# A change to a kernel

A Trainium2 kernel in Tile. Each change is traced through the code before it is run; then its result is given, and at the end why.

## The inputs

From the reference program:

~~~python
D_MODEL = 1024
BATCH = 1
SEQ = 256
DEPTH = 2
N_A_LAYERS = DEPTH // 2
N_B_LAYERS = DEPTH - N_A_LAYERS
HEAD_DIM = 64
N_HEADS_A = D_MODEL // HEAD_DIM
WIDTH_A = N_HEADS_A * HEAD_DIM
DECAY_LORA = 64
ICLR_LORA = 64
N_HEADS_B = D_MODEL // HEAD_DIM
WIDTH_B = N_HEADS_B * HEAD_DIM
MOBA_BLOCK = 256
MOBA_TOPK = 3
QUERY_CHUNK = 16
ROPE_THETA = 500000.0
ROPE_DIM = HEAD_DIM // 4
RMS_EPS = 1e-6
GN_EPS = 64e-5
NEG = -1e30
kernel_name = "yoco_rwkv7_moba_hybrid"
_drawn_inputs = setup_inputs
def setup_inputs(seed: int = 0) -> dict:
    key = jax.random.key(seed)
    ks = jax.random.split(key, 24)
    D, NA, NB_ = D_MODEL, N_A_LAYERS, N_B_LAYERS
    in_a = 4 * WIDTH_A + DECAY_LORA + ICLR_LORA
    nrm = jax.random.normal
    return {
        "x": nrm(ks[0], (BATCH, SEQ, D), jnp.float32),
        "norm_a": 1.0 + 0.02 * nrm(ks[1], (NA, D), jnp.float32),
        "mu_a": jax.random.uniform(ks[2], (NA, 6, D), jnp.float32),
        "w_in_a": nrm(ks[3], (NA, D, in_a), jnp.float32) * D ** -0.5,
        "w0_a": jax.random.uniform(ks[4], (NA, D), jnp.float32, -5.0, 0.0),
        "w2_a": nrm(ks[5], (NA, DECAY_LORA, D), jnp.float32) * 0.5 * DECAY_LORA ** -0.5,
        "a0_a": 0.1 * nrm(ks[6], (NA, D), jnp.float32),
        "a2_a": nrm(ks[7], (NA, ICLR_LORA, D), jnp.float32) * 0.5 * ICLR_LORA ** -0.5,
        "kk_a": 0.85 + 0.05 * nrm(ks[8], (NA, D), jnp.float32),
        "ka_a": 1.0 + 0.05 * nrm(ks[9], (NA, D), jnp.float32),
        "rk_a": 0.1 * nrm(ks[10], (NA, N_HEADS_A, HEAD_DIM), jnp.float32),
        "gn_w_a": 1.0 + 0.02 * nrm(ks[11], (NA, D), jnp.float32),
        "gn_b_a": 0.02 * nrm(ks[12], (NA, D), jnp.float32),
        "w_out_a": nrm(ks[13], (NA, WIDTH_A, D), jnp.float32) * WIDTH_A ** -0.5,
        "norm_kv": 1.0 + 0.02 * nrm(ks[14], (D,), jnp.float32),
        "w_kv": nrm(ks[15], (D, 2 * WIDTH_B), jnp.float32) * D ** -0.5,
        "k_norm": 1.0 + 0.02 * nrm(ks[16], (HEAD_DIM,), jnp.float32),
        "norm_b": 1.0 + 0.02 * nrm(ks[17], (NB_, D), jnp.float32),
        "w_in_b": nrm(ks[18], (NB_, D, 2 * WIDTH_B), jnp.float32) * D ** -0.5,
        "q_norm_b": 1.0 + 0.02 * nrm(ks[19], (NB_, HEAD_DIM), jnp.float32),
        "w_out_b": nrm(ks[20], (NB_, WIDTH_B, D), jnp.float32) * WIDTH_B ** -0.5,
    }
def setup_inputs(seed=0):
    import zlib
    import numpy as np
    out = dict(_drawn_inputs(seed))
    spreads = {}
    factors = {'norm_a': 2.817,
     'w2_a': 4.331,
     'kk_a': 4.387,
     'gn_w_a': 6.696,
     'gn_b_a': 6.624,
     'norm_kv': 8.0,
     'k_norm': 8.0,
     'norm_b': 8.0,
     'q_norm_b': 8.0}
    for name, (base, spread) in spreads.items():
        noise = np.random.default_rng([zlib.crc32(name.encode()), seed]).standard_normal(out[name].shape)
        drawn = base * np.exp(spread * noise) if base else spread * noise
        out[name] = jnp.asarray(drawn.astype(out[name].dtype))
    for name, factor in factors.items():
        out[name] = (out[name] * factor).astype(out[name].dtype)
    return out
~~~

## The kernel

This version passes the check below. Parts that the changes do not touch are left out, as marked.

~~~python
import heapq
import math
from collections import deque
from contextlib import ExitStack
import concourse.bass as bass
import concourse.tile as tile
from concourse import mybir
from concourse._compat import with_exitstack
F32 = mybir.dt.float32
F32R = mybir.dt.float32r
AF = mybir.ActivationFunctionType
ALU = mybir.AluOpType
AX = mybir.AxisListType
P = 128
T = 256
NB = 2
D = 1024
KT = 8
H = 16
C = 64
EC = math.exp(-0.5)
RMS_EPS = 1e-6
GN_EPS = 64e-5
NEG = -1e30
C_ID, C_STRICT, C_INCL, C_NEG, C_COS, C_SIN, C_TH, C_TRI, C_END = 0, 128, 192, 256, 640, 672, 704, 706, 834
class Event:
    def __init__(self):
        self.done, self.waiters = None, []
class Op:
    def __init__(self, eng, us, emit, alt=None, table=None, columns=0.0, banks=()):
        self.eng, self.us, self.emit, self.alt, self.table = eng, us, emit, alt, table
        self.columns, self.banks = columns, banks
class Slots:
    def __init__(self, weave, places, make, urgent=False):
        self.weave, self.places, self.make, self.urgent = weave, list(places), make, urgent
        self.waiters, self.since, self.held = [], 0.0, {}
    def wait(self, prio, resume, n):
        self.weave.seq += 1
        self.waiters.append((prio if self.urgent else 0, self.weave.seq, resume, n))
        self.waiters.sort(key=lambda w: w[:2])
    def take(self, n):
        got = []
        for _ in range(max(n, 1)):
            place = self.places.pop(0)
            got.append(self.make(place))
            self.held[tensor_name(got[-1])] = place
        return got if n else got[0]
    def give(self, tile):
        self.places.append(self.held.pop(tensor_name(tile)))
        self.since = self.weave.now
        self.weave.grant(self)
def tensor_name(x):
    return tensor_name(x[0]) if isinstance(x, list) else x.tensor.name
class Weave:
    def __init__(self):
        self.now, self.seq, self.heap = 0.0, 0, []
        self.queue = {e: [] for e in ("PE", "V", "S", "G", "D")}
        self.until = dict.fromkeys(self.queue, 0.0)
        self.table, self.parts, self.banks, self.recent = None, 0, {}, deque()
    def at(self, t, f):
        self.seq += 1
        heapq.heappush(self.heap, (t, self.seq, f))
    def spawn(self, gen, prio):
        end, last, fresh = Event(), [None], [0.0]
        self.parts += 1
        def resume(value=None, waited=False):
            if waited:
                fresh[0] = self.now + LAT
            while True:
                try:
                    w = gen.send(value)
                except StopIteration:
                    self.parts -= 1
                    self.fire(end)
                    return
# ... lines 76 to 79 left out
                    def through(op):
                        left[0] -= 1
                        if not left[0]:
                            last[0] = op.eng if len(ops) == 1 else None
                            resume()
# ... lines 85 to 105 left out
    def grant(self, slots):
        while slots.waiters and len(slots.places) >= max(slots.waiters[0][3], 1):
            _, _, resume, n = slots.waiters.pop(0)
            taken = slots.take(n)
            self.at(self.now, lambda: resume(taken, True))
    def fire(self, event):
        event.done = self.now
        for resume in event.waiters:
            self.at(self.now, lambda resume=resume: resume(waited=True))
    def submit(self, op, prio, last, fresh, through):
        self.seq += 1
        for o in (op, op.alt) if op.alt else (op,):
            ready = max(fresh, self.now + (OWN[o.eng] if last == o.eng else LAT))
            self.queue[o.eng].append((prio, self.seq, ready, o, op, through))
            self.at(ready, lambda: None)
    def cooling(self):
        while self.recent and self.recent[0][0] < self.now - WINDOW:
            self.recent.popleft()
        return sum(c for _, c in self.recent) < KEEP
    def dispatch(self):
        for eng, queue in self.queue.items():
            while self.until[eng] <= self.now + 1e-9:
                best, cooling = None, eng == "PE" and self.cooling()
                for entry in queue:
                    prio, seq, ready, o, op, _ = entry
                    if ready > self.now + 1e-9 or any(self.others(eng, b) > self.now + 1e-9 for b in o.banks):
                        continue
                    if op.alt and o is op.alt and self.backlog(op, prio) + op.us < o.us + ALT:
# ... lines 134 to 152 left out
                self.until[eng] = self.now + us
                for b in o.banks:
                    self.banks[b] = eng, self.now + us + LAT
                    self.at(self.now + us + LAT, lambda: None)
                self.at(self.now + us, lambda: None)
                self.at(self.now + us + (2.0 if eng == "D" else 0.0), lambda o=o, f=through: f(o))
    def others(self, eng, bank):
        last, t = self.banks.get(bank, (eng, 0.0))
        return 0.0 if last == eng else t
    def backlog(self, op, prio):
        return max(0.0, self.until[op.eng] - self.now) + sum(x[3].us for x in self.queue[op.eng]
                                                             if x[4] is not op and (x[0], x[1]) < (prio, 1e9) and x[2] <= self.now + 1e-9)
    def run(self):
        while self.heap:
            self.now = self.heap[0][0]
            while self.heap and self.heap[0][0] <= self.now + 1e-9:
                heapq.heappop(self.heap)[2]()
            if not (self.heap and self.heap[0][0] <= self.now + 1e-9):
                self.dispatch()
        assert not self.parts, "parts that wait for what never comes"
def size(ap):
    return math.prod(ap.shape[1:])
def banks(*aps):
    return {x.tensor.name for x in aps if hasattr(x, "tensor") and x.tensor.name.startswith(("ps", "acc"))}
def lane(eng, obj, cost):
    class Lane:
        def __getattr__(self, name):
            def make(*a, **k):
                n = max(size(x) for x in list(a) + list(k.values()) if hasattr(x, "shape"))
                us, table = cost(name, n, a, k)
                return Op(eng, us, lambda: getattr(obj, name)(*a, **k), table=table, banks=banks(*a, *k.values()))
            return make
    return Lane()
def cost_v(name, n, a, k):
    fast = name in ("tensor_copy", "tensor_scalar") and not banks(*a, *k.values())
    pointer = name == "scalar_tensor_tensor" or name == "tensor_scalar" and hasattr(a[2], "shape")
    return 0.067 + n / (1910 if fast else 960) + (0.06 if pointer else 0.0), None
def cost_s(name, n, a, k):
    func = a[2]
    table = {AF.Exp: "exp", AF.Sigmoid: "sigmoid", AF.Silu: "silu"}.get(func)
    return 0.08 + n / 1200 + (0.09 if "accum_out" in k else 0.0), table
def cost_g(name, n, a, k):
    if k.get("op") == ALU.pow:
        return 0.29 + 0.175 * n, None
    return {"memset": 0.05 + 0.00082 * n, "tensor_scalar": 0.14 + 0.0034 * n}.get(name, 0.15 + 0.0021 * n), None
@with_exitstack
def yoco(ctx, tc, consts, x, norm_a, mu_a, w_in_a, w0_a, w2_a, a0_a, a2_a, kk_a, ka_a, rk_a,
         gn_w_a, gn_b_a, w_out_a, norm_kv, w_kv, k_norm, norm_b, w_in_b, q_norm_b, w_out_b, out, dbg=None):
    nc = tc.nc
    x2, out2 = x[0], out[0]
    cp = ctx.enter_context(tc.tile_pool(name="cp", bufs=1))
    up = ctx.enter_context(tc.tile_pool(name="up", bufs=1))
    pd = ctx.enter_context(tc.tile_pool(name="pd", bufs=4, space=bass.MemoryType.PSUM))
    ps = ctx.enter_context(tc.tile_pool(name="ps", bufs=4, space=bass.MemoryType.PSUM))
    ctx.enter_context(tc.manual_schedule())
    HB = [(n, b) for n in range(2) for b in range(NB)]
    weave = Weave()
    spawn = weave.spawn
    V, S, G = lane("V", nc.vector, cost_v), lane("S", nc.scalar, cost_s), lane("G", nc.gpsimd, cost_g)
    cnt = [0]
    def nm(s):
        cnt[0] += 1
        return f"{s}{cnt[0]}"
    def T_(tag, name, shape=(P, 512), dt=F32):
        return up.tile(list(shape), dt, name=nm(name), tag=tag, bufs=1)
    def keep(shape, name):
        return cp.tile(list(shape), F32, name=nm(name))
    def places(pool, tags, shape, dt=F32, urgent=False):
        return Slots(weave, tags, lambda tag: pool.tile(list(shape), dt, name=nm(tag + "_"), tag=tag, bufs=1), urgent)
    def pairs(names, n, shape, dt):
        return Slots(weave, range(n), lambda i: [up.tile(list(shape), dt, name=nm(s + "_"), tag=f"{s}{i}", bufs=1) for s in names])
    u2 = places(up, [f"u{i}" for i in range(N_U2)], (P, 512), urgent=URGENT[0])
    bank = places(ps, [f"ps{i}" for i in range(4)], (P, 512), urgent=URGENT[1])
    accs = places(pd, [f"acc{i}" for i in range(4)], (P, 512))
    raws = places(up, [f"raw{i}" for i in range(N_RAW)], (P, 2, 512))
    bvs = places(up, [f"bv{i}" for i in range(3)], (P, 512))
    prs = places(up, [f"bv{i}" for i in range(3)] + ["xw"], (P, 384))
    zs = pairs(("zhi", "zlo"), 4, (P, 4, T), F32R)
    his = pairs(("whi", "wlo"), 3, (P, 2, 512), F32R)
    def pe(*mms):
        return Op("PE", sum(m[0] for m in mms), lambda: [m[1]() for m in mms], columns=sum(m[2] for m in mms),
                  banks=set().union(*(m[3] for m in mms)))
    def mm(dst, l, r, us, **kw):
        return us, lambda: nc.tensor.matmul(dst, l, r, **kw), size(r) * (1 if l.dtype == F32R else 4) * l.shape[0] * size(l) / P / P, banks(dst)
    def tr(dst, src, idt):
        return 0.1085, lambda: nc.tensor.transpose(dst, src, idt), 256 * src.shape[0] / P, banks(dst)
    def tr4(pt, src):
        return pe(*(tr(pt[:, i * P:(i + 1) * P], src[:, i * P:(i + 1) * P], ident) for i in range(4)))
    def dma(*pairs):
        us = sum(max(0.475, math.prod(a.shape) * 4 / 360e3 * (2 if a.shape[-1] < 128 else 1)) for a, _ in pairs)
        return Op("D", us, lambda: [nc.sync.dma_start(a, b) for a, b in pairs])
    def either(a, b):
        a.alt = b
        return a
    def copy(dst, src, scale=1.0):
        s = S.activation(dst, src, AF.Copy, scale=scale)
        v = V.tensor_copy(dst, src) if scale == 1.0 else V.tensor_scalar(dst, src, scale, None, op0=ALU.mult)
        v.us = 0.067 + size(src) / 960
        return either(s, v) if s.us < v.us else either(v, s)
    def vg(name, *a, **k):
        return either(getattr(V, name)(*a, **k), getattr(G, name)(*a, **k))
    def split(src, hi, lo, us2=None):
        yield S.activation(hi, src, AF.Copy)
        yield vg("tensor_tensor", lo, src, hi.bitcast(F32), op=ALU.subtract)
    def dump(key, ap):
        if dbg is not None and key in dbg:
            nc.sync.dma_start(dbg[key], ap)
    def bc(ap, n):
        return ap.unsqueeze(2).to_broadcast([ap.shape[0], ap.shape[1], n])
    def hs(n):
        return slice(n * 512, (n + 1) * 512)
    def heads(t):
        return t.rearrange("p (h k) -> p h k", k=64)
    def v4(t):
        return t.rearrange("p (j q k) -> p j q k", q=2, k=64)
    ev = {}
    def event(key):
        return ev.setdefault(key, Event())
    def fire(key):
        weave.fire(event(key))
    half = keep((P, 8), "half")
    nc.gpsimd.memset(half, -0.5)
    warm = keep((P, 1), "warm")
    nc.scalar.activation(warm, half[:, 0:1], AF.Tanh)
    con = keep((P, C_TRI), "con")
    xb = {(n, b): T_(f"kk{n}{b}", "x") for n, b in HB}
    vrow, vrow2 = T_("tmp", "vrow", (56, P)), T_("z1", "vrow", (16, P))
    wl = T_("ab", "wl", (P, KT, 2, 64))
    def fetch(key, *pairs):
        yield dma(*pairs)
        fire(key)
    def fetch_first(b):
        for n in range(2):
            spawn(fetch(f"x{n}{b}", (xb[n, b], x2[b * P:(b + 1) * P, hs(n)])), -3)
    fetch_first(0)
    spawn(fetch("ident", (con[:, 0:128], consts[:, 0:128])), -3)
    spawn(fetch("vrow", (vrow[0:8], norm_a[0].rearrange("(a p) -> a p", p=P)),
                (vrow[8:56], mu_a[0].rearrange("i (a p) -> (i a) p", p=P))), -3)
    fetch_first(1)
    spawn(fetch("wl", *((wl[:, :, i, :], w_in_a[0, :, c:c + 64].rearrange("(a p) f -> p a f", p=P))
                        for i, c in enumerate((1024, 3136)))), -3)
    spawn(fetch("vrow2", (vrow2[0:8], norm_kv.rearrange("(a p) -> a p", p=P)),
                (vrow2[8:16], norm_b[0].rearrange("(a p) -> a p", p=P))), -1)
    def bvec(src, n):
        t = yield bvs
        yield dma((t, bass.AP(tensor=src.tensor, offset=src.offset + n * 512, ap=[[0, P], [1, 512]])))
        return t
    ident = con[:, C_ID:C_ID + 128]
    m_strict = con[:, C_STRICT:C_STRICT + 64]
    m_incl = con[:, C_INCL:C_INCL + 64]
    m_neg = con[:, C_NEG:C_NEG + 384]
    w_th = [con[:, C_TH + i:C_TH + i + 1] for i in range(2)]
    def rsqrt(t, scale, eps):
        yield G.tensor_scalar(t, t, scale, eps, op0=ALU.mult, op1=ALU.add)
        yield G.tensor_tensor(t, t, half[:, 0:t.shape[1]], op=ALU.pow)
    vT = keep((P, 72), "vT")
    tri_r = cp.tile([P, P], F32R, name="tri_r")
    na_T, nkv_T, nb_T = vT[:, 0:8], vT[:, 56:64], vT[:, 64:72]
    quarters, loaded = [], {}
    def quarter(wap, kq, col, wide=None):
        quarters.append((wap, kq, col, wide))
        return len(quarters) - 1
    def loads():
        for i, (wap, kq, col, wide) in enumerate(quarters):
            raw = yield raws
            spawn(load(i, raw, dma((raw, wap[kq * 256:(kq + 1) * 256, col:col + 512].rearrange("(a p) f -> p a f", p=P)))), -2.5 if i == 0 else 0)
    def load(i, raw, op):
        yield op
        loaded["raw", i] = raw
        fire(f"raw{i}")
    def splits():
        for i, (_, _, _, wide) in enumerate(quarters):
            if wide is None:
                hi, lo = yield his
            else:
                pair = yield zs
                hi, lo = (t.rearrange("p a t -> p (a t)").rearrange("p (k f) -> p k f", f=512) for t in pair)
            yield event(f"raw{i}")
            raw = loaded["raw", i]
            spawn(split_quarter(i, raw, hi, lo), PR["w" if i >= 4 else "first"])
    def split_quarter(i, raw, hi, lo):
        yield from split(raw, hi, lo)
        raws.give(raw)
        loaded[i] = hi, lo
        fire(f"w{i}")
    def drop(i):
        (his if quarters[i][3] is None else zs).give(loaded[i][0])
    def products(acc, z, kq, w):
        for k2 in range(2):
            kt = kq * 2 + k2
            yield pe(*(mm(acc, z(l, kt), w[r][:, k2, :], 0.2155, start=(kt == 0 and i == 0), stop=(kt == KT - 1 and i == 2))
                       for i, (l, r) in enumerate(((0, 1), (1, 0), (0, 0)))))
    jobs = []
    def dense(label, zget, wap, col, evac, gates, wide=False, order=None, used=None):
# ... lines 347 to 376 left out
    def dense_T(label, z, wap, col, evac, gates):
        ids = [quarter(wap, kq, col) for kq in range(4)]
        def job():
# ... lines 380 to 384 left out
            for kq in range(4):
                yield event(f"w{ids[kq]}")
                w = loaded[ids[kq]]
                for k2, i in ((k2, i) for k2 in range(2) for i in range(2)):
                    kt = kq * 2 + k2
                    yield pe(*(mm(acc[i][:, j * T:(j + 1) * T], w[r][:, k2, (i * 2 + j) * P:(i * 2 + j + 1) * P], z(l, kt), 0.1092,
                                  start=(kt == 0 and m == 0 and j == 0), stop=(kt == KT - 1 and m == 2), skip_group_check=True)
                               for j in range(2) for m, (l, r) in enumerate(((0, 1), (1, 0), (0, 0)))))
                drop(ids[kq])
            for i in range(2):
# ... lines 395 to 397 left out
    def dense2(zget, wap, evac, prio, gate=None):
        first = [(kq, n, quarter(wap, kq, n * 512)) for kq in range(2) for n in range(2)]
        order = [(n, kq) for n in range(2) for kq in (2, 3)] if gate else [(n, kq) for kq in (2, 3) for n in range(2)]
        second = {k: quarter(wap, k[1], k[0] * 512, i if gate and i < 2 else None) for i, k in enumerate(order)}
        def job():
            acc = {}
# ... lines 404 to 431 left out
    def dense_jobs():
        for job in jobs:
            yield from job()
    hT = [T_(f"h{q}", "hT", (P, 4, T + 1)) for q in range(2)]
    xxT = [T_(f"h{2 + q}", "xxT", (P, 4, T + 1)) for q in range(2)]
    sw, ia, eL, enL, dL, eLT = {}, {}, {}, {}, {}, {}
    kkh, k2, alpha, M1, M2, rho, rk_b = {}, {}, {}, {}, {}, {}, {}
    zmix, places_of, kab, w2x = {}, {}, {}, {}
    bon = [keep((P, H), "bon") for b in range(NB)]
    def norm_row(b):
        ssq = keep((P, 2), "ssq")
        for n in range(2):
            yield event(f"x{n}{b}")
            yield S.activation(T_(f"bk{b * 2 + n}", "sq"), xb[n, b], AF.Square, accum_out=ssq[:, n:n + 1])
        r = keep((P, 1), "rs")
        yield V.tensor_tensor(r, ssq[:, 0:1], ssq[:, 1:2], op=ALU.add)
        yield from rsqrt(r, 1.0 / D, RMS_EPS)
        return r
    def normed(b, q, r):
        bs = slice(b * P, (b + 1) * P)
        b1 = slice(b * P + 1, (b + 1) * P + 1)
        xn = T_(f"k2{q}{b}", "xn")
        yield V.tensor_scalar(xn, xb[q, b], r, None, op0=ALU.mult)
# ... lines 455 to 458 left out
        else:
            yield [S.activation(hT[q][:, i, b1], pt[:, i * P:(i + 1) * P], AF.Copy, scale=na_T[:, 4 + i:5 + i])
                   for i in range(4)]
        bank.give(pt)
# ... lines 463 to 467 left out
    def block(b):
        r = yield from norm_row(b)
        yield event("vT")
        for q in range(2):
            spawn(normed(b, q, r), 1 + b)
    def columns(rows, o):
        n = rows.shape[0]
        pv = yield bank
        yield pe(tr(pv[:, 0:n], rows, ident[0:n, 0:n]))
        yield V.tensor_copy(vT[:, o:o + n], pv[:, 0:n])
        bank.give(pv)
    def late_gains():
        yield event("vrow2")
        yield from columns(vrow2, 56)
        fire("gains")
    def start():
        yield event("vrow")
        yield event("ident")
        yield from columns(vrow, 0)
        fire("vT")
        yield event("wl")
        wm = T_("z0", "wm", (P, KT, 2, 64))
        spawn(lora(wm), 3)
        yield [vg("tensor_tensor", wm[:, :, which, :], wl[:, :, which, :], bc(vT[:, 8 + mi * 8:16 + mi * 8], 64), op=ALU.mult)
               for which, mi in enumerate((1, 4))]
        fire("wm")
    def small_loads():
        for n in range(2):
            for which, (w_, b_) in enumerate(((w2_a, w0_a), (a2_a, a0_a))):
                t = w2x[n, which] = T_(f"nbk{n}{which}", "w2x")
                spawn(fetch(f"w2x{n}{which}", (t[0:64, :], w_[0, :, hs(n)]), (t[64:65, :], b_[:, hs(n)])), -2)
        for key, src, n in (("ka0", ka_a, 0), ("kk0", kk_a, 0), ("ka1", ka_a, 1)):
            kab[key] = yield from bvec(src, n)
            fire(key)
        tri = T_("xw", "tri", (P, P))
        yield dma((tri, consts[:, C_TRI:C_END]))
        yield V.tensor_copy(tri_r, tri)
        fire("tri")
        yield dma((con[:, 128:C_TRI], consts[:, 128:C_TRI]))
    def mixed_split(key, i, after, prio):
        for e in after:
            yield event(e)
        halves = places_of[key] = []
        zmix[key] = lambda b: lambda part, kt: halves[kt // 4][part][:, kt % 4, b * P:(b + 1) * P]
        def piece(q, ts):
            z = yield u2
            n = ts.stop - ts.start
            z = z[:, 0:2 * n].rearrange("p (a t) -> p a t", t=n)
            for a in range(2):
                kt = q * 2 + a
                t1 = slice(ts.start + 1, ts.stop + 1)
                yield V.scalar_tensor_tensor(z[:, a, :], xxT[kt // 4][:, kt % 4, t1], vT[:, 8 + i * 8 + kt:9 + i * 8 + kt],
                                             hT[kt // 4][:, kt % 4, t1], op0=ALU.mult, op1=ALU.add)
# ... lines 521 to 525 left out
        if key in SINGLE:
            for _ in range(2):
                halves.append((yield zs))
            blocks_ = [slice(b * P, (b + 1) * P) for b in range(NB)]
            ends = []
            for b, ts in enumerate(blocks_):
                for q in range(2):
                    yield event(f"xx{b}{q}")
                    ends += [spawn(piece(q * 2 + a, ts), prio + b * 0.4 + (q * 2 + a) * 0.1) for a in range(2)]
        else:
            ends = []
            for q in range(4):
                if q % 2 == 0:
                    halves.append((yield zs))
                ends.append(spawn(piece(q, slice(0, T)), prio + q * 0.1))
        fire("at " + key)
        for e in ends:
            yield e
        fire("z" + key)
    def low_rank(b, wm, pl):
        for src, w, key in ((hT, wl, "hT"), (xxT, wm, "xx")):
            if w is wm:
                yield event("wm")
            for q in range(2):
                yield event(f"{key}{b}{q}")
                yield pe(*(mm(pl[:, 0:P], w[:, kt].rearrange("p u f -> p (u f)"),
                              src[q][:, kt % 4, b * P + 1:(b + 1) * P + 1], 0.214,
                              start=(w is wl and kt == 0), stop=(w is wm and kt == KT - 1)) for kt in range(q * 4, q * 4 + 4)))
        fire(f"lora{b}")
    def lora(wm):
        pls = []
        for b in range(NB):
            pls.append((yield bank))
        for b in range(NB):
            spawn(low_rank(b, wm, pls[b]), 3)
        for b in range(NB):
            yield event(f"lora{b}")
        tl = []
        for which in range(2):
            t = T_(f"bk{2 + which}", "tl", (65, T))
            yield G.memset(t[64:65, :], 1.0)
            for b in range(NB):
                yield S.activation(t[0:64, b * P:(b + 1) * P], pls[b][which * 64:which * 64 + 64, 0:P], (AF.Tanh, AF.Copy)[which])
            tl.append(t)
        for b in range(NB):
            bank.give(pls[b])
        def rate(n, b, which):
            dst, tag = ((sw, "sw"), (ia, "ia"))[which]
            t = T_(f"{tag}{n}{b}", tag)
            yield event(f"w2x{n}{which}")
            pu = yield bank
            yield pe(mm(pu, tl[which][:, b * P:(b + 1) * P], w2x[n, which][0:65, :], 0.853, start=True, stop=True))
            yield S.activation(t, pu, AF.Sigmoid)
            bank.give(pu)
            dst[n, b] = t
            fire(f"{tag}{n}{b}")
        for n in range(2):
            spawn(prep_k(n), 4 + n)
            spawn(decay(n), 3 + n)
        for n, b in HB:
            for which in range(2):
                spawn(rate(n, b, which), 3 + n * 0.5)
    def decay(n):
        yield event("tri")
        eLT[n] = keep((P, 4, 4), "eLT")
        for b in range(NB):
            spawn(cumulated(n, b), PR[f"cs{n}"])
    def cumulated(n, b):
        yield event(f"sw{n}{b}")
        pair = yield u2, 2
        parts = [t.bitcast(F32R) for t in pair]
        yield from split(sw[n, b], *parts)
        e1, e2, e3 = T_(f"eL{n}{b}", "eL"), T_(f"en{n}{b}", "enL"), sw[n, b]
        pc = yield bank
        yield pe(*(mm(pc, tri_r, t, 0.2155, start=i == 0, stop=i == 1) for i, t in enumerate(parts[::-1])))
        pe_ = yield bank
        yield pe(*(mm(pe_[:, j * 2:j * 2 + 2], t[:, j * P:(j + 1) * P], tri_r[:, 63:128:64], 0.055, start=i == 0, stop=i == 1)
                   for j in range(4) for i, t in enumerate(parts[::-1])))
        for _ in range(2):
            u2.give(pair[_])
        yield [S.activation(e1, pc, AF.Exp, scale=-EC), S.activation(e2, pc, AF.Exp, scale=EC),
               S.activation(eLT[n][:, :, 2 * b:2 * b + 2], pe_[:, 0:8].rearrange("p (j c) -> p j c", c=2), AF.Exp, scale=-EC)]
        bank.give(pc)
        bank.give(pe_)
        yield [V.memset(e3[0:1, :], 1.0), V.memset(e3[64:65, :], 1.0)]
        yield dma((e3[1:64, :], e1[0:63, :]), (e3[65:128, :], e1[64:127, :]))
        eL[n, b], enL[n, b], dL[n, b] = e1, e2, e3
        fire(f"decay{n}{b}")
    def prep_k(n):
        yield event(f"ka{n}")
        for b in range(NB):
            kkh[n, b] = T_(f"kk{n}{b}", "kkh")
            f = T_(f"k2{n}{b}", "k2")
            k2[n, b] = f
            yield event(f"ia{n}{b}")
            yield vg("tensor_scalar", f, ia[n, b], 1.0, None, op0=ALU.subtract)
            yield vg("tensor_tensor", f, f, kab[f"ka{n}"], op=ALU.mult)
            fire(f"prep{n}{b}")
        bvs.give(kab[f"ka{n}"])
        if n == 0:
            rk_b[0] = yield from bvec(rk_a, 0)
            fire("rk0")
    def evac_k(n):
        def f(b, acc):
            yield event(f"prep{n}{b}")
            yield event(f"kk{n}")
            yield [V.tensor_tensor(kkh[n, b], acc, kab[f"kk{n}"], op=ALU.mult),
                   V.scalar_tensor_tensor(k2[n, b], k2[n, b], 1.0, acc, op0=ALU.add, op1=ALU.mult)]
            accs.give(acc)
            fire(f"k{n}{b}")
            spawn(forms(n, b), PR[f"forms{n}"])
            if b == 1:
                yield event(f"k{n}0")
                bvs.give(kab[f"kk{n}"])
                if n == 0:
                    kab["kk1"] = yield from bvec(kk_a, 1)
                    fire("kk1")
                else:
                    rk_b[1] = yield from bvec(rk_a, 1)
                    fire("rk1")
        return f
    def forms(n, b):
        sq = yield u2
        yield S.activation(sq, kkh[n, b], AF.Square)
        nrm = keep((P, 8), "nrm")
        yield V.tensor_reduce(out=nrm, in_=heads(sq), op=ALU.add, axis=AX.X)
        u2.give(sq)
        yield V.tensor_scalar(nrm, nrm, 1e-24, None, op0=ALU.max)
        yield G.tensor_tensor(nrm, nrm, half, op=ALU.pow)
        kh = kkh[n, b]
        yield V.tensor_tensor(heads(kh), heads(kh), bc(nrm, 64), op=ALU.mult)
        yield event(f"decay{n}{b}")
        al, bt = dL[n, b], ia[n, b]
# ... lines 659 to 675 left out
        def f(b, acc):
            rho[n, b] = eL[n, b]
            yield event(f"decay{n}{b}")
            rt = yield u2
            yield [S.activation(rt, acc, AF.Copy), V.tensor_tensor(eL[n, b], acc, eL[n, b], op=ALU.mult)]
            accs.give(acc)
            fire(f"r{n}{b}")
            yield event(f"krk{n}{b}")
            yield vg("tensor_tensor", k2[n, b], rt, k2[n, b], op=ALU.mult)
            u2.give(rt)
            yield V.tensor_reduce(out=bon[b][:, n * 8:(n + 1) * 8], in_=heads(k2[n, b]), op=ALU.add, axis=AX.X)
            fire(f"bon{n}{b}")
        return f
    BK, WL, RR, NBK, AB, Z, uv = {}, {}, {}, {}, {}, {}, {}
    def transposed(n, b, qi):
# ... lines 691 to 695 left out
        for cc in range(2):
            c = 2 * b + cc
            if qi == 0:
                ops.append(copy(WL[n, c][0:64, 0], pv4[0:64, :, cc, :]))
                ops.append(copy(WL[n, c][64:128, 1], pv4[64:128, :, cc, :]))
            elif qi == 3:
                ops.append(copy(WL[n, c][:, 2], pv4[:, :, cc, :]))
            else:
                ops.append(copy(BK[n, c][:, :, qi - 1, :], pv4[:, :, cc, :]))
        yield ops
        bank.give(pt)
    def chunk_products(n, c):
        own = [slice(q * 64, q * 64 + 64) for q in range(2)]
        gs = yield bank, 2
        g = [t.rearrange("p (j x) -> p j x", j=4) for t in gs]
        yield pe(*(mm(g[q][:, j, :], BK[n, c][own[q], j, :, :].rearrange("p s t -> p (s t)"), WL[n, c][own[q], q:3:2 - q, j, :],
                      0.2155, start=True, stop=True) for j in range(4) for q in range(2)))
        ends = [spawn(chunk_out(n, c, q, g[q]), PR[f"G{n}"]) for q in range(2)]
        for e in ends:
            yield e
    def chunk_out(n, c, q, g):
        own = slice(q * 64, q * 64 + 64)
        oth = slice(64 - q * 64, 128 - q * 64)
        yield [S.activation(AB[n][own, c * 4:c * 4 + 4, :], g[own, :, 0:64], AF.Copy),
               V.tensor_tensor(WL[n, c][oth, q], g[oth, :, 0:64], m_strict[oth].unsqueeze(1).to_broadcast([64, 4, 64]),
                               op=ALU.mult),
               V.tensor_tensor(RR[n, c][:, q], g[:, :, 64:128], m_incl.unsqueeze(1).to_broadcast([P, 4, 64]), op=ALU.mult)]
        bank.give(g)
    def in_chunks(n, prio):
# ... lines 725 to 740 left out
        for c in range(3):
            b, cc = divmod(c, 2)
            t = NBK[n, c] = T_(f"nbk{n}{c}", "NBK", (P, 4, 2, 64))
            rows = slice(cc * 64, cc * 64 + 64)
            yield dma((t[0:64].rearrange("p j q k -> p (j q k)"), M1[n, b][rows, :]),
                      (t[64:128].rearrange("p j q k -> p (j q k)"), M2[n, b][rows, :]))
        fire(f"NBK{n}")
        for e in ends:
            yield e
        fire(f"G{n}")
    def view(t, off, *dims):
        return bass.AP(tensor=t.tensor, offset=t.offset + off, ap=[t.ap[0]] + [list(d) for d in dims])
    def inverse(n):
        A, tmp = AB[n], T_("tmp", "tmp")
        XF = T_("xa", "XF", (P, 16, 32))
        xw = T_("xw", "xw", (P, 2, 16, 16))
        XA, X, M = xw[:, 0], xw[:, 1], XF[:, 0:2]
        def contract(dst, neg, a_, x_, dims):
            m, strides = math.prod(dims), []
            for d in dims:
                m //= d
                strides.append([m, d])
            tv = view(tmp, 0, *strides)
            yield V.tensor_tensor(tv, a_, x_, op=ALU.mult)
            yield V.tensor_reduce(out=dst, in_=tv, op=ALU.add, axis=AX.X, negate=neg)
        def quads(t, o):
            return t[:, :, o:o + 32].rearrange("p m (u t) -> p t u m", u=2)
        yield [G.memset(X, 0.0)]
        yield [G.memset(bass.AP(tensor=X.tensor, offset=X.offset, ap=[X.ap[0], [17, 16]]), 1.0)]
        for qd in range(4):
            rows = slice(qd * 32, qd * 32 + 32)
            yield V.transpose(XF[rows], quads(A[rows], (qd % 2) * 32))
        yield V.tensor_scalar(XA, XF[:, :, 0:16], w_th[0], None, op0=ALU.mult)
        yield V.scalar_tensor_tensor(XA, XF[:, :, 16:32], w_th[1], XA, op0=ALU.mult, op1=ALU.add)
# ... lines 775 to 786 left out
        ZD, XN = zx[:, 0], zx[:, 1]
# ... lines 788 to 791 left out
        p3 = pq.rearrange("p (m t) -> p m t", t=32)
        yield [pe(*(mm(p3[r:r + 32, m, :], A[r:r + 16, m, r % 64:r % 64 + 32], XN[r:r + 16, m, :], 0.034, start=True,
                      stop=True, tile_position=(r, r)) for m in range(i, i + 4) for r in range(0, 128, 32)))
               for i in range(0, 16, 4)]
        QS = T_("qs", "QS", (P, 16, 32))
        yield [copy(QS, p3), G.memset(Zn, 0.0)]
        bank.give(pq)
        pz = yield bank
        p3 = pz[:, 0:256].rearrange("p (m t) -> p m t", t=16)
        yield [pe(*(mm(p3[r:r + 32, m, :], QS[r:r + 32, m, :], ZD[r:r + 32, m, 16:32], 0.034, start=True, stop=True,
                      tile_position=(r, r)) for m in range(i, i + 4) for r in range(0, 128, 32)))
               for i in range(0, 16, 4)]
        yield V.tensor_tensor(ZD[:, :, 16:32], ZD[:, :, 16:32], p3, op=ALU.subtract)
        bank.give(pz)
        yield V.transpose(XN, ZD)
        tops = [(q, m, slice(q * 64, q * 64 + 32), slice(q * 64 + 32, q * 64 + 64)) for m in range(16) for q in range(2)]
        pq = yield bank
        p3 = pq.rearrange("p (m t) -> p m t", t=32)
        yield [pe(*(mm(p3[bot, m, :], A[top, m, 32:64], XN[top, m, :], 0.0415, start=True, stop=True,
                      tile_position=(q * 64, q * 64 + 32)) for q, m, top, bot in tops[i:i + 8]))
               for i in range(0, 32, 8)]
        fire(f"A{n}")
        QS = T_("qs", "QS", (P, 16, 32))
        yield [S.activation(QS[32:64], p3[32:64], AF.Copy), V.tensor_copy(QS[96:128], p3[96:128])]
        bank.give(pq)
        def spread(qd):
            rows, o = slice(qd * 32, qd * 32 + 32), (qd % 2) * 32
            yield either(V.tensor_copy(Zn[rows, :, o:o + 32], ZD[rows]), S.activation(Zn[rows, :, o:o + 32], ZD[rows], AF.Copy))
        ends = [spawn(spread(qd), PR[f"inv{n}"]) for qd in range(4)]
        pz = yield bank
        p3 = pz.rearrange("p (m t) -> p m t", t=32)
        yield [pe(*(mm(p3[top, m, :], QS[bot, m, :], ZD[bot, m, :], 0.0415, start=True, stop=True,
                      tile_position=(q * 64 + 32, q * 64)) for q, m, top, bot in tops[i:i + 8]))
               for i in range(0, 32, 8)]
        yield [S.activation(Zn[0:32, :, 32:64], p3[0:32], AF.Copy, scale=-1.0),
               V.tensor_scalar(Zn[64:96, :, 32:64], p3[64:96], -1.0, None, op0=ALU.mult)]
        bank.give(pz)
# ... lines 829 to 833 left out
    def evac_v(n):
        def f(b, acc):
# ... lines 836 to 840 left out
            vt = vn[n, b] = T_(f"ia{n}{b}", "vn")
            yield copy(vt, acc)
            accs.give(acc)
            mv = keep((P, 8), "mv")
# ... lines 845 to 847 left out
            for cc in range(2):
                rows = slice(cc * 64, cc * 64 + 64)
                yield [vg("tensor_tensor", uv[n, 2 * b + cc][64 - q * 64:128 - q * 64, q], v4(vt)[rows, :, q, :],
                          m4[rows, :, q, :], op=ALU.add) for q in range(2)]
                fire(f"v{n}{2 * b + cc}")
        return f
    def evac_g(n):
        def f(b, acc):
            yield event(f"NBK{n}")
            t = T_(f"kk{n}{b}", "sg")
            sg[n, b] = t
            yield S.activation(t, acc, AF.Silu)
            accs.give(acc)
            spawn(bonus(n, b), PR[f"bonus{n}"])
        return f
    def load_gains():
        yield event("rk1")
        for n in range(2):
            gnb_b[n] = yield from bvec(gn_b_a, n)
            gnw_b[n] = yield from bvec(gn_w_a, n)
            fire(f"gn{n}")
# ... lines 869 to 882 left out
    def recurrence(n, c):
        b, cc = divmod(c, 2)
        rows = slice(cc * 64, cc * 64 + 64)
        yield event(f"v{n}{c}")
        t, wl_ = uv[n, c], WL[n, c]
        own = [slice(q * 64, q * 64 + 64) for q in range(2)]
        j3 = lambda ap: ap[:, 0:256].rearrange("p (j k) -> p j k", k=64)
        jq = [(j, q) for j in range(4) for q in range(2)]
        if c < 3:
# ... lines 892 to 894 left out
        pw = j3(pw_)
        yield pe(*(mm(pw[own[q], j, :], wl_[own[1 - q] if c == 0 else slice(0, 128), q, j, :],
                      t[own[1 - q] if c == 0 else slice(0, 128), q, j, :], 0.088, start=True, stop=True) for j, q in jq))
        ws_ = yield u2
        ws = j3(ws_)
# ... lines 900 to 903 left out
        pu = j3(pu_)
        yield pe(*(mm(pu[own[q], j, :], Z[n][own[q], c * 4 + j, :], ws[own[q], j, :], 0.088, start=True, stop=True)
                   for j, q in jq))
        u2.give(ws_)
        yield early
        yield [S.activation(t[0:64, 0], pu[0:64], AF.Copy, scale=-1.0),
               V.tensor_scalar(t[64:128, 1], pu[64:128], -1.0, None, op0=ALU.mult)]
        bank.give(pu_)
        fire(f"U{n}{c}")
        if c < 3:
            yield pe(*(mm(st[own[q], j, :], NBK[n, c][:, j, q, :], t[:, q, j, :], 0.088, start=(c == 0), stop=True,
                          skip_group_check=True) for j, q in jq))
            yield event(f"v{n}{c + 1}")
            yield [V.tensor_tensor(uv[n, c + 1][own[q], q], st[own[q]],
                                   eLT[n][own[q], :, c].unsqueeze(2).to_broadcast([64, 4, 64]), op=ALU.mult) for q in range(2)]
            bank.give(pst)
    def from_state(n, c, st):
        t = uv[n, c]
        own = [slice(q * 64, q * 64 + 64) for q in range(2)]
        if st is not None:
            yield pe(*(mm(st[own[q]].rearrange("p j k -> p (j k)"), ident[own[q], own[q]],
                          t[own[q], q].rearrange("p j k -> p (j k)"), 0.22, start=True, stop=False, skip_group_check=True)
                       for q in range(2)))
        early = Event()
        spawn(chunk_y(n, c, early), PR[f"y{n}"])
        yield early
    def chunk_y(n, c, early):
        b, cc = divmod(c, 2)
        rows = slice(cc * 64, cc * 64 + 64)
        t, wl_ = uv[n, c], WL[n, c]
        own = [slice(q * 64, q * 64 + 64) for q in range(2)]
        jq = [(j, q) for j in range(4) for q in range(2)]
        if c > 0:
            py_ = yield bank
            py = py_[:, 0:256].rearrange("p (j k) -> p j k", k=64)
            yield pe(*(mm(py[own[q], j, :], wl_[own[q], 2, j, :], t[own[q], q, j, :], 0.088, start=(j == 0), stop=False,
                          skip_group_check=True) for j, q in jq))
        weave.fire(early)
        yield event(f"U{n}{c}")
        if c == 0:
            py_ = yield bank
            py = py_[:, 0:256].rearrange("p (j k) -> p j k", k=64)
        yield pe(*(mm(py[own[q], j, :], RR[n, c][:, q, j, :], t[:, q, j, :], 0.088, start=(c == 0), stop=True,
                      skip_group_check=True) for j, q in jq))
        if cc == 0:
            yn[n, b] = T_(f"en{n}{b}", "yn")
        y4 = v4(yn[n, b])[rows]
        yield [copy(y4[:, :, q, :], py[own[q]]) for q in range(2)]
        bank.give(py_)
        fire(f"y{n}{c}")
        if cc:
            yield event(f"y{n}{c - 1}")
            spawn(group_norm(n, b), PR[f"gn{n}"])
    def transpose_split(src, hi, lo):
        pt = yield bank
        yield tr4(pt, src)
        p3 = pt.rearrange("p (a t) -> p a t", t=P)
        yield S.activation(hi, p3, AF.Copy)
        yield V.tensor_tensor(lo, p3, hi.bitcast(F32), op=ALU.subtract)
        bank.give(pt)
    zo, zo_pair = {}, {}
    def places_zo():
        yield event("at g")
        for n in range(2):
            zo_pair[n] = yield zs
            fire(f"at zo{n}")
# ... lines 970 to 975 left out
        yield V.tensor_reduce(out=vr, in_=heads(sq), op=ALU.add, axis=AX.X)
# ... lines 977 to 979 left out
        yield V.tensor_tensor(y, y, sg[n, b], op=ALU.mult)
        yield pw_
        yield V.tensor_tensor(heads(y), heads(y), bc(vr, 64), op=ALU.mult)
        yield V.tensor_tensor(y, y, vn[n, b], op=ALU.add)
# ... lines 984 to 987 left out
    def chain(n):
        if n:
            for e in ("G0", "NBK0", "zg"):
                yield event(e)
        yield event(f"alpha{n}0")
        yield spawn(in_chunks(n, PR[f"T{n}"]), PR[f"T{n}"])
        yield spawn(inverse(n), PR[f"inv{n}"])
        for c in range(4):
            yield from recurrence(n, c)
        for c in range(4):
            yield event(f"y{n}{c}")
        fire(f"rec{n}")
    def zmix_of(key):
        return lambda b: zmix[key](b)
    uses = {}
    def used(key):
        def f(kq):
            uses[key, kq // 2] = uses.get((key, kq // 2), 0) + 1
            if uses[key, kq // 2] == 4:
                zs.give(places_of[key][kq // 2])
        return f
    for i, label in enumerate(ORDER_A):
        key, n = label[0], int(label[1])
        col = {"k": 1088, "r": 0, "v": 2112, "g": 3200}[key] + n * 512
# ... lines 1012 to 1014 left out
    def load_x1():
        yield event("rec0")
        for n, b in HB:
            x1[n, b] = T_(f"w{n * 2 + b}", "x1")
            yield dma((x1[n, b], x2[b * P:(b + 1) * P, hs(n)]))
        fire("x1")
# ... lines 1021 to 1023 left out
    ZT = [f"{a}0{b}" for a in ("sw", "ia", "eL", "kk") for b in range(2)]
    def evac_x1(n, b, acc):
        yield event("x1")
        t = x1[n, b]
        yield V.tensor_tensor(t, acc, t, op=ALU.add)
# ... lines 1029 to 1045 left out
        bank.give(pt)
    def split1(z, parts, key):
        yield from split(z, *parts)
        u2.give(z)
        fire(key)
    def squares(n, b):
        s_ = yield u2
        yield S.activation(s_, x1[n, b], AF.Square, accum_out=ssq1[b][:, n:n + 1])
        u2.give(s_)
        fire(f"ssq{n}{b}")
        if n == 1:
            yield event(f"ssq0{b}")
            yield V.tensor_tensor(rs1[b], ssq1[b][:, 0:1], ssq1[b][:, 1:2], op=ALU.add)
            yield from rsqrt(rs1[b], 1.0 / D, RMS_EPS)
            fire(f"rs{b}")
    def blocks(d_):
        return lambda b: lambda part, kt: d_[kt // 4, b][part][:, kt % 4, :]
    dense2(blocks(zo), w_out_a[0], evac_x1, PR["x1"], lambda n, b: f"zo{n}{b}")
    rt_ = keep((P, 2, NB, 2, 16), "rot")
    gT = keep((P, 2), "gT")
    def tables():
# ... lines 1067 to 1069 left out
        g2 = g_[:, 128:384].rearrange("p (w i k) -> p w i k", w=2, i=2)
        yield dma(*((gqk[:, w, :], bass.AP(tensor=s_.tensor, offset=s_.offset, ap=[[0, P], [1, 64]]))
                    for w, s_ in enumerate((k_norm, q_norm_b))))
        for w in range(2):
            cs_ = con[:, C_COS:C_COS + 64].rearrange("p (s b k) -> p b s k", s=2, b=2)
# ... lines 1075 to 1083 left out
        pg = yield bank
        yield pe(*(tr(pg[:, w * P:(w + 1) * P], g2[:, w].rearrange("p i k -> p (i k)"), ident) for w in range(2)))
        yield V.tensor_copy(gT, pg[:, 0:256:128])
        bank.give(pg)
# ... lines 1088 to 1090 left out
    def evac_qk(w, n):
        def f(b, acc):
# ... lines 1093 to 1096 left out
            sq = yield u2
            yield S.activation(sq, acc, AF.Square, scale=rs1[b])
            rs = keep((P, 8), "rsq")
            yield V.tensor_reduce(out=rs, in_=heads(sq), op=ALU.add, axis=AX.X)
# ... lines 1101 to 1117 left out
            yield S.activation(qkT[w, n][:, :, b * P:(b + 1) * P], pt.rearrange("p (a t) -> p a t", t=P), AF.Copy,
                               scale=gT[:, w:w + 1])
            bank.give(pt)
            fire(f"qk{w}{n}{b}")
        return f
    vB, sgT = {}, {}
    def evac_vB(n):
        def f(b, acc):
            yield event(f"rs{b}")
            vB[n, b] = T_(("sw", "eL")[n] + f"1{b}", "vB")
            yield S.activation(vB[n, b], acc, AF.Copy, scale=rs1[b])
            accs.give(acc)
            fire(f"vB{n}{b}")
        return f
    rsT = []
    def factors():
        pt = yield bank
        for b in range(NB):
            yield event(f"rs{b}")
            yield pe(tr(pt[:, b * P:(b + 1) * P], rs1[b].to_broadcast([P, P]), ident))
        rsT.append(T_("ia10", "rsT", (P, T)))
        yield V.tensor_copy(rsT[0], pt[:, 0:T])
        bank.give(pt)
        fire("rsT")
    def evac_gB(n):
        def f(i, acc):
            yield event("rsT")
            o = yield u2
            o3 = o.rearrange("p (j t) -> p j t", j=2)
            yield V.tensor_tensor(o3, acc.rearrange("p (j t) -> p j t", j=2), rsT[0].unsqueeze(1).to_broadcast([P, 2, T]), op=ALU.mult)
            accs.give(acc)
            sgT[n, i] = T_(f"bk{n * 2 + i}", "sgT", (P, 2, T))
            yield S.activation(sgT[n, i], o3, AF.Silu)
            u2.give(o)
            fire(f"sg{n}{i}")
        return f
# ... lines 1154 to 1156 left out
    def scores(n, j):
        pr = yield prs, 2
        sc = yield bank, 2
        own = [slice(q * 64, q * 64 + 64) for q in range(2)]
        kT, qT = qkT[0, n], qkT[1, n]
        yield pe(*(mm(sc[q][:, 0:128], qT[own[q], j, 0:P], kT[own[q], j, 0:P], 0.2155, start=True, stop=True) for q in range(2)),
                 *(mm(sc[q][:, 128:384], qT[own[q], j, P:T], kT[own[q], j, :], 0.43, start=True, stop=True) for q in range(2)))
        for q in range(2):
            spawn(softmax(n * 8 + j * 2 + q, sc[q], pr[q]), PR["soft"])
    def softmax(h, sc, pr):
        parts = [(slice(0, 128), slice(2 * h, 2 * h + 1)), (slice(128, 384), slice(2 * h + 1, 2 * h + 2))]
        yield V.tensor_tensor(pr, sc[:, 0:384], m_neg, op=ALU.add)
        bank.give(sc)
        yield [V.tensor_reduce(out=mxs[:, o], in_=pr[:, c], op=ALU.max, axis=AX.X, negate=True) for c, o in parts]
        yield [S.activation(pr[:, c], pr[:, c], AF.Exp, bias=mxs[:, o], accum_out=rsum[:, o]) for c, o in parts]
        r2 = rsum[:, 2 * h:2 * h + 2]
        yield V.reciprocal(r2, r2)
        yield [either(V.tensor_scalar(pr[:, c], pr[:, c], rsum[:, o], None, op0=ALU.mult),
                      S.activation(pr[:, c], pr[:, c], AF.Copy, scale=rsum[:, o])) for c, o in parts]
        place = yield pts
        pt = yield bank
# ... lines 1178 to 1212 left out
    def attention(n):
        for w in range(2):
            for b in range(NB):
                yield event(f"qk{w}{n}{b}")
        for j in range(4):
            if j % 2 == 0:
                spawn(values(n, j // 2), PR["values"])
            spawn(scores(n, j), PR["scores"])
    zkv, zb = blocks(skv), blocks(sb_)
    gkv, gb = [f"skv1{b}" for b in range(NB)], [f"sb1{b}" for b in range(NB)]
    for i, label in enumerate(ORDER_B):
# ... lines 1224 to 1228 left out
        else:
            dense(label + "B", z, w, col + n * 512, evac, gate, order=FIRST if i == 0 else None)
    def store(dst, src):
        yield dma((dst, src))
    def evac_out(n, b, acc):
        t = x1[n, b]
        for o in (0, 256):
            yield V.tensor_tensor(t[:, o:o + 256], acc[:, o:o + 256], t[:, o:o + 256], op=ALU.add)
            spawn(store(out2[b * P:(b + 1) * P, n * 512 + o:n * 512 + o + 256], t[:, o:o + 256]), 0)
        accs.give(acc)
    dense2(lambda b: lambda part, kt: zf[kt // 4, kt % 4 // 2][part][:, kt % 2, b * P:(b + 1) * P], w_out_b[0], evac_out, PR["out"])
    def warm_up():
        z = T_("xx", "zero", (P, P))
        yield V.memset(z, 0.0)
        yield WARM[0]
        t = yield bank
        while weave.now < WARM[1]:
            yield pe(mm(t[:, 0:P], z, z, 0.2155, start=True, stop=True))
        bank.give(t)
    def zeros():
        for q in range(2):
            yield G.memset(hT[q][:, :, 0:1], 0.0)
# ... lines 1251 to 1273 left out
LAT, SWITCH, ALT = 0.2, 2, -0.5
OWN = {"PE": 0.0, "V": 0.13, "S": 0.115, "G": 0.096, "D": 0.0}
PR = {"first": 4, "k0": 6, "r0": 6, "k1": 6, "r1": 6, "v0": 6, "v1": 6, "g0": 6, "g1": 6, "cs0": 3, "cs1": 4, "forms0": 7, "forms1": 11,
# ... lines 1277 to 1280 left out
ORDER_A = ("k0", "r0", "k1", "r1", "v0", "v1", "g0", "g1")
FIRST = [(0, 0), (1, 0), (2, 0), (0, 1), (1, 1), (2, 1), (3, 0), (3, 1)]
SINGLE = "k"
ORDER_B = ("k0", "q0", "g0", "v0", "k1", "q1", "g1", "v1")
N_U2, N_RAW = 4, 3
URGENT = (1, 1)
COLD, WINDOW, KEEP, WARM = 6.8, 3.4133, 3900, (1.1, 10.2)
# ... lines 1288 to 1311 left out
_INS = ['x', 'norm_a', 'mu_a', 'w_in_a', 'w0_a', 'w2_a', 'a0_a', 'a2_a', 'kk_a', 'ka_a', 'rk_a', 'gn_w_a', 'gn_b_a',
        'w_out_a', 'norm_kv', 'w_kv', 'k_norm', 'norm_b', 'w_in_b', 'q_norm_b', 'w_out_b']
def kernel(**inputs):
# ... lines 1315 to 1321 left out
    for name, a in [("consts", _constants())] + [(n, inputs[n]) for n in _INS]:
        a = _np.ascontiguousarray(a)
        arrays[f"in_{name}_dram"] = a
        args.append(nc.dram_tensor(f"in_{name}_dram", a.shape, _mybir.dt.from_np(a.dtype), kind="ExternalInput").ap())
    out = nc.dram_tensor("out_0_dram", (1, T, D), _mybir.dt.from_np(_np.dtype("float32")), kind="ExternalOutput").ap()
# ... lines 1327 to 1331 left out
~~~

## The check

Each version is built for the chip and then run in the instruction-level simulator with its race detector on. The run must end, and the outputs must be finite and agree with the reference within bounds. A version can fail by a data race, a semaphore race, a deadlock, NaN or inf, wrong values, a read of memory that it has not written, or a refusal by the build. The simulator fills memory that was never written with NaN and refuses most reads of bytes that still belong to an earlier tile. Tile gives a tile its slot at its first write; tiles of one tag take their slots in the order in which the code first writes them, while other ready work may be reordered; a deadlock over slots is found when the kernel is built.

## Change 1, to the kernel above

~~~diff
--- before.py
+++ after.py
@@ -235,7 +235,7 @@
     def mm(dst, l, r, us, **kw):
         return us, lambda: nc.tensor.matmul(dst, l, r, **kw), size(r) * (1 if l.dtype == F32R else 4) * l.shape[0] * size(l) / P / P, banks(dst)
     def tr(dst, src, idt):
-        return 0.1085, lambda: nc.tensor.transpose(dst, src, idt), 256 * src.shape[0] / P, banks(dst)
+        return 0.1085 * src.shape[0] / P, lambda: nc.tensor.transpose(dst, src, idt), 256 * src.shape[0] / P, banks(dst)
     def tr4(pt, src):
         return pe(*(tr(pt[:, i * P:(i + 1) * P], src[:, i * P:(i + 1) * P], ident) for i in range(4)))
     def dma(*pairs):
@@ -598,18 +598,20 @@
         e1, e2, e3 = T_(f"eL{n}{b}", "eL"), T_(f"en{n}{b}", "enL"), sw[n, b]
         pc = yield bank
         yield pe(*(mm(pc, tri_r, t, 0.2155, start=i == 0, stop=i == 1) for i, t in enumerate(parts[::-1])))
-        pe_ = yield bank
-        yield pe(*(mm(pe_[:, j * 2:j * 2 + 2], t[:, j * P:(j + 1) * P], tri_r[:, 63:128:64], 0.055, start=i == 0, stop=i == 1)
-                   for j in range(4) for i, t in enumerate(parts[::-1])))
         for _ in range(2):
             u2.give(pair[_])
-        yield [S.activation(e1, pc, AF.Exp, scale=-EC), S.activation(e2, pc, AF.Exp, scale=EC),
-               S.activation(eLT[n][:, :, 2 * b:2 * b + 2], pe_[:, 0:8].rearrange("p (j c) -> p j c", c=2), AF.Exp, scale=-EC)]
+        yield [S.activation(e1, pc, AF.Exp, scale=-EC), S.activation(e2, pc, AF.Exp, scale=EC)]
         bank.give(pc)
-        bank.give(pe_)
         yield [V.memset(e3[0:1, :], 1.0), V.memset(e3[64:65, :], 1.0)]
         yield dma((e3[1:64, :], e1[0:63, :]), (e3[65:128, :], e1[64:127, :]))
         eL[n, b], enL[n, b], dL[n, b] = e1, e2, e3
+        pes = yield bank, 2
+        rows = [slice(c * 64 + 32, c * 64 + 64) for c in range(2)]
+        yield pe(*(tr(pes[c][:, j * 32:j * 32 + 32], e1[rows[c], j * P:(j + 1) * P], ident[rows[c], rows[c]])
+                   for j in range(4) for c in range(2)))
+        yield [copy(eLT[n][:, :, 2 * b + c], pes[c][:, 31:128:32]) for c in range(2)]
+        for c in range(2):
+            bank.give(pes[c])
         fire(f"decay{n}{b}")
     def prep_k(n):
         yield event(f"ka{n}")
~~~

### Trace

1. Diff, hunk by hunk.
 - Hunk 1: `tr` scales its time estimate by `src.shape[0] / P`. The emitted transpose is unchanged. This affects every user of `tr`.
 - Hunk 2a: in `cumulated`, the bank `pe_` and its eight small matmuls against `tri_r[:, 63:128:64]` are removed, as are its Exp into `eLT` and its `bank.give(pe_)`.
 - Hunk 2b: after the DMA into `e3`, `pes = yield bank, 2` takes two PSUM places. Eight transposes read `e1` rows 32:64 and 96:128, and two `copy` ops fill `eLT[n][:, :, 2 * b + c]`. Both places are then given back, before `fire(f"decay{n}{b}")`.

2. Hunk 1. For a source of 128 partitions the estimate stays 0.1085. `columns(vrow, 0)` has 56 rows and now gets 0.0475, and `vrow2` has 16 and gets 0.0136. `us` feeds only the planner's `until` and its ready times. Could a shorter estimate remove a wait? Waits between engines come from the tile accesses of the emitted instructions, not from `us`, so only the emission order can shift. `columns` still emits its copy after its `pe` has come through and gives the bank after that copy.

3. Is the replaced value the same number? Formerly `pe_[f, j*2+c]` was the sum over s of `t[s, j*128+f] * tri_r[s, 63+64c]`, followed by Exp with scale -EC. The matmul into `pc` has `tri_r` as stationary operand, so `pc[t, f]` is the sum over s of `tri_r[s, t] * part[s, f]`, and `e1` is Exp(-EC * pc). Hence the old value for chunk c and feature j*128+f is `e1[63+64c, j*128+f]`. The identity holds whatever triangle `_constants` puts there, because the same `tri_r` columns are used. Both hi and lo parts enter `pc`.

4. Indices of the transposes. `rows[0]` is 32:64 and `rows[1]` is 96:128.
 - First trip, j=0, c=0: the source `e1[32:64, 0:128]` is [32,128], the identity `ident[32:64, 32:64]` is [32,32], and the destination `pes[0][:, 0:32]` is [128,32]. Column 31 of it is row 63 of `e1`.
 - Middle trip, j=2, c=1: the source is `e1[96:128, 256:384]` and the destination is `pes[1][:, 64:96]`. Column 95 is row 127.
 - Last trip, j=3, c=1: the destination is columns 96:128 and column 127 is row 127.

 The slice `31:128:32` names 31, 63, 95, 127, four columns, matching j=0..3. The target `eLT[n][:, :, 2*b+c]` is [128,4] with j on its free axis, and `recurrence` reads `eLT[n][own[q], :, c]` with c from 0 to 2 as the global chunk. Chunk 2b+c agrees. Every column read has been written by a transpose.

5. Does the 32-row identity block hold an identity? `ident` is `con[:, 0:128]`, and `from_state` uses `ident[own[q], own[q]]` as a diagonal block, so a 32-row diagonal block is one as well. Its load precedes: `start` waits on `event("ident")` before it spawns `lora`, which spawns `decay`. The later DMA into `con[:, 128:C_TRI]` touches other columns.

6. Row tiles and PSUM. Sources starting at partitions 32 and 96 sit in different row groups, and both write all 128 output partitions. The Trainium skill's PSUM page says that two TensorE writes from different row tiles of one tiling mode into one bank × quadrant collide, and that it is up to software to ensure synchronization between them. Do the two ever share a bank? c selects `pes[c]`, and the two entries are separate `ps` tags of shape (P, 512), one 2 KiB bank each. All four transposes in one bank come from one row tile. A previous tenant of either bank was read by ScalarE or VectorE before its `give`, so the new tile's first write waits for those reads. A later tenant waits for the two copies.

7. Is partition 96 a legal start for a 32-row operand? The Trainium skill's TensorE page lists start partitions 0/32/64/96, with the row position taken from where the operands start in SBUF. Source and identity both start at 32, or both at 96, and the outputs start at 0. The difference from `inverse` is that its matmuls at row 96 pass `tile_position` explicitly while `tr` leaves it to the builder. The printed lines show derivation only for 64-row starts, as in `scores`. Legality on the chip closes; how the builder derives 96 is not printed and stays a residual doubt.

8. Data entering the array: all 32 rows of each source. `S.activation(e1, pc, AF.Exp, scale=-EC)` writes all 128 rows and 512 columns, and that op is yielded before the transposes. The sums come from sigmoids over at most a block of rows, so values stay finite.

9. Who changes `e1` afterwards? `evac_r` writes `eL[n, b]` in place, and its line `yield event(f"decay{n}{b}")` precedes that write. The fire now comes after the transposes and the copies. `eL[n, b] = e1` is assigned before the new `yield bank, 2`, so another coroutine could see the dictionary entry early. `rho[n, b] = eL[n, b]` does read the name before the event wait, but coming too early there would be a missing key, and this assignment happens no later relative to the event than before. The use as data follows the event.

10. Removed waits: `pe_` also made `u2.give` follow the small matmuls. The pair is now given after the `pc` matmuls, the last readers of `parts`. `e3` is `sw[n, b]`. Its memsets follow the split's reads, and Tile orders them.

11. The two copies. `copy` yields an op with an alternative on VectorE or ScalarE. Sources are fp32 PSUM and the destination is fp32 SBUF, legal for both engines, and at most one PSUM input is read. If the two run on different engines they read different banks and write interleaved but disjoint elements (stride 4). `recurrence` reads `eLT` under the same name; the tile dependency orders this across engines.

12. Can `bank, 2` block for ever? There are four places. `pc` is given before the request, so `cumulated` holds none while it waits, where formerly it held one and asked for another. `grant` serves the head waiter only, so a request for two can hold up later ones. With `pst`, one `py_` and the place of `factors` held, one is free. With an extra `py_` of the previous chunk held, that holder needs no further bank after its `U` event and drains. `lora` gives both `pls` before spawning `decay`. `warm_up` ends at 10.2. `factors` keeps one place while awaiting `rs`. Likely no circle follows.

13. Forecast. The values match exactly by index, the banks are split by row tile, and the slots return. The riskiest new access is the pair of transposes from row groups 32 and 96 running side by side, closed by `pes[c]` giving each its own bank. The remaining doubt is the builder's derived position at partition 96 and a shifted emission order. The version is expected to pass.

Verdict before the run: it passes the check (chance of passing: 70 in 100).

### Result

The version passed the check.

## Why change 1 passed

A near version failed with a data race:

~~~text
PsumBankConflict: PSUM bank conflict (core 0): PE WRITE(ps2_152_537) and the earlier PE WRITE(ps2_152_537) both use PSUM bank 6, partitions 0-31, and nothing orders them: the earlier instruction is PE instruction #136 and engine PE is only synchronized with PE instructions through #107. PSUM collision: two Tensor Engine matmuls from different row tiles (stationary operands at SBUF partitions 32 and 96, tiling mode 32x128) write the same PSUM bank quadrant (partitions 0-127 and 0-127) without ordering. The PE array runs different row tiles of one tiling mode concurrently; on trn2 this is NRT error 1004 (PSUM_COLLISION) at 4 or more fp32 columns per matmul and silently wrong sums at 1-2 column [cut]
~~~

From that version to this one:

~~~diff
--- before.py
+++ after.py
@@ -606,9 +606,11 @@
         yield dma((e3[1:64, :], e1[0:63, :]), (e3[65:128, :], e1[64:127, :]))
         eL[n, b], enL[n, b], dL[n, b] = e1, e2, e3
-        pe_ = yield bank
-        yield pe(*(tr(pe_[:, (j * 2 + c) * 32:(j * 2 + c) * 32 + 32], e1[c * 64 + 32:c * 64 + 64, j * P:(j + 1) * P],
-                      ident[c * 64 + 32:c * 64 + 64, c * 64 + 32:c * 64 + 64]) for j in range(4) for c in range(2)))
-        yield copy(eLT[n][:, :, 2 * b:2 * b + 2], pe_[:, 31:256:32].rearrange("p (j c) -> p j c", c=2))
-        bank.give(pe_)
+        pes = yield bank, 2
+        rows = [slice(c * 64 + 32, c * 64 + 64) for c in range(2)]
+        yield pe(*(tr(pes[c][:, j * 32:j * 32 + 32], e1[rows[c], j * P:(j + 1) * P], ident[rows[c], rows[c]])
+                   for j in range(4) for c in range(2)))
+        yield [copy(eLT[n][:, :, 2 * b + c], pes[c][:, 31:128:32]) for c in range(2)]
+        for c in range(2):
+            bank.give(pes[c])
         fire(f"decay{n}{b}")
     def prep_k(n):
~~~

The easiest place to break was the pair of transpose sources: `rows = [slice(c * 64 + 32, c * 64 + 64) for c in range(2)]` puts them at SBUF partitions 32 and 96, two row tiles of the PE array, while each output covers all 128 PSUM partitions. The Trainium skill's PSUM page says that two TensorE writes from different row tiles of one tiling mode into one bank and quadrant collide, and that software must keep them apart; queue order is not enough.

`pes = yield bank, 2` gives each c its own place, and `tr(pes[c][:, j * 32:j * 32 + 32], ...)` sends four transposes of one row tile to one bank.

The near version took one `pe_ = yield bank` and wrote all eight transposes into it, at columns `(j * 2 + c) * 32`. Its columns were disjoint, but its bank was shared. The message names just that: two PE writes to `ps2_152_537`, PSUM bank 6, stationary operands at partitions 32 and 96, tiling mode 32x128, with nothing ordering them.

The values hold because columns 31, 63, 95 and 127 of `pes[c]` are row 63 or 127 of `e1` for j = 0 to 3, and `e1` is the Exp of `pc`, built from the same `tri_r` columns as the removed product.

On a chip. No chip run of this version is shown, and a pass in the simulator leaves that open.

The trace in hindsight. Step 6 decided it: different row tiles, hence separate banks. One sentence there is false: "A previous tenant of either bank was read by ScalarE or VectorE before its `give`". In `warm_up` the bank `t` receives only `pe(mm(t[:, 0:P], z, z, ...))` and goes to `bank.give(t)` with no reader. Those matmuls use all 128 rows, so the row-tile argument is not hurt. Step 2 is also false where it says that `us` feeds only `until` and ready times and that only the emission order can shift: `us` also sets how long `self.banks` holds a bank, and since `dispatch` compares `backlog` when an op has an `alt`, a shorter estimate can shift which engine gets such an op. Step 7's doubt is settled: the near version's message shows row tiles at 32 and 96 taken from plain transposes, and this version built and ran. Step 12's slot question is settled for this build. Step 9 rested on a left-out line for the name `evac_r`, and steps 9 and 12 partly on left-out users of `eL` and `bank`.

To carry over. When transposes or matmuls are cut to operands that start at different 32-row partitions, list for each PSUM bank the row tiles that write it: disjoint columns in one bank do not help, while one bank per row tile does.
